# A change to a kernel

A Trainium2 kernel in raw Bass. Each change is traced through the code before it is run; then its result is given, and at the end why.

## The inputs

From the reference program:

~~~python
D_MODEL = 1024
BATCH = 1
SEQ = 256
DEPTH = 2
DEC_BATCH = 8
DEC_SEQ = 4
PAST_LEN = 1024
PAGE_SIZE = 128
HEAD_DIM = 64
A_HEADS = 6
A_BRANCHES = ((128, 1), (512, 4), (2048, 16))
A_MAX_WINDOW = 2048
B_HEADS = 10
B_KV_HEADS = 2
B_BLOCK = 256
B_TOPK = 3
Q_CHUNK = 128
C_WIDTH = 512
C_GROUP = 16
C_GROUPS = C_WIDTH // C_GROUP
C_STATE = 64
D_HEADS = 8
D_Q_LORA = 256
D_KV_LORA = 128
D_NOPE = 64
D_ROPE = 32
D_VDIM = 64
ROPE_THETA = 10000.0
P_HEADS = 8
P_NKEYS = 128
P_EXPERTS = P_NKEYS * P_NKEYS
P_DKEY = 256
P_TOPK = 16
P_CHUNK = 256
EPS = 1e-6
N_EVEN = (DEPTH + 1) // 2
N_ODD = DEPTH // 2
EVEN_IN = 3 * A_HEADS * HEAD_DIM + B_HEADS * HEAD_DIM + 2 * B_KV_HEADS * HEAD_DIM
EVEN_OUT = (A_HEADS + B_HEADS) * HEAD_DIM
ODD_IN = C_WIDTH + D_Q_LORA + D_KV_LORA + D_ROPE
ODD_OUT = C_WIDTH + D_HEADS * D_VDIM
kernel_name = 'hybrid_dilated_moba_s5_mla_peer_step'
F32 = jnp.float32
~~~

The reference program's inputs, by name, type and shape:

~~~text
x_prompt: float32 [1, 256, 1024]
x_sample: float32 [8, 4, 1024]
cache_a_k: float32 [1, 8, 1024, 6, 64]
cache_a_v: float32 [1, 8, 1024, 6, 64]
cache_b_k: float32 [1, 80, 128, 2, 64]
cache_b_v: float32 [1, 80, 128, 2, 64]
state_c_re: float32 [1, 8, 32, 64]
state_c_im: float32 [1, 8, 32, 64]
cache_d_ckv: float32 [1, 80, 128, 128]
cache_d_kpe: float32 [1, 80, 128, 32]
page_table: int32 [8, 8]
g_mix: float32 [2, 1024]
g_ffn: float32 [2, 1024]
ev_w_in: float32 [1, 1024, 2048]
ev_w_out: float32 [1, 1024, 1024]
ev_g_qa: float32 [1, 64]
ev_g_ka: float32 [1, 64]
ev_g_qb: float32 [1, 64]
ev_g_kb: float32 [1, 64]
od_w_in: float32 [1, 1024, 928]
od_w_out: float32 [1, 1024, 1024]
s5_a_re: float32 [1, 32, 64]
s5_a_im: float32 [1, 32, 64]
s5_log_dt: float32 [1, 32]
s5_b_re: float32 [1, 32, 64, 16]
s5_b_im: float32 [1, 32, 64, 16]
s5_c_re: float32 [1, 32, 16, 64]
s5_c_im: float32 [1, 32, 16, 64]
s5_d: float32 [1, 512]
s5_w_glu: float32 [1, 512, 512]
s5_b_glu: float32 [1, 512]
mla_g_cq: float32 [1, 256]
mla_g_ckv: float32 [1, 128]
mla_w_uq: float32 [1, 256, 768]
mla_w_uk: float32 [1, 128, 512]
mla_w_uv: float32 [1, 128, 512]
mla_g_qn: float32 [1, 64]
mla_g_qr: float32 [1, 32]
mla_g_kn: float32 [1, 64]
mla_g_kr: float32 [1, 32]
peer_w_q: float32 [2, 1024, 2048]
peer_k1: float32 [2, 8, 128, 128]
peer_k2: float32 [2, 8, 128, 128]
peer_u: float32 [2, 16384, 1024]
peer_v: float32 [2, 16384, 1024]
~~~

## The kernel

This version passes the check below. Parts that the changes do not touch are left out, as marked.

~~~python
import math
import numpy as np
import concourse.bass as bass
from concourse import mybir
from contextlib import ExitStack
F32 = mybir.dt.float32
F32R = mybir.dt.float32r
BF16 = mybir.dt.bfloat16
U32 = mybir.dt.uint32
I32 = mybir.dt.int32
ALU = mybir.AluOpType
ACT = mybir.ActivationFunctionType
AX = mybir.AxisListType.X
ds = bass.ds
P = 128
D = 1024
KC = D // P
SEQ, DEC_B, DEC_T = 256, 8, 4
NS = DEC_B * DEC_T
NT = SEQ + NS
TILES = ((0, P, 0), (1, P, P), (2, NS, SEQ))
PAST, PAGE = 1024, 128
PAGES = PAST // PAGE
# ... lines 24 to 33 left out
DH, DN, DR = 8, 64, 32
# ... lines 35 to 38 left out
ROWS = 32
# ... lines 40 to 63 left out
        self.region, self.size, self.at = regions[base], size, 0
    def skip_to(self, at):
        self.at = at
# ... lines 67 to 84 left out
def build(nc, I, O, stop=4):
    ctx = ExitStack()
    with ctx:
        sems = {}
        def sem(name):
            if name not in sems:
                sems[name] = ctx.enter_context(nc.semaphore(name))
            return sems[name]
# ... lines 93 to 98 left out
        def tile_at(name, shape, at, dt=F32, parts=P):
            return nc.alloc_sbuf_tensor_at(name, [parts] + shape, dt, offset=base + 4 * at)[(slice(None),) * (1 + len(shape))]
# ... lines 101 to 106 left out
        before = keep.take(NBLK, NBLK)
# ... lines 108 to 170 left out
        HID_AT, HT_AT = 5960, 3 * D
        HB = [HID_AT + k * ROWS * NT for k in range(5)]
        TAIL = HB[4]
        HID = tile_at("hidden_rows", [4, NT, ROWS], HID_AT)
        W_Q4 = [tile_at(f"w_q{n}", [KC, 512], HB[1 + n // 2] + 4096 * (n % 2)) for n in range(4)]
        KEYS2 = [tile_at(f"keys{n}", [PH, NK], HB[1 + n] + 8192) for n in range(2)]
        QT = tile_at("peer_q_t", [2 * PH, NT], HB[3])
        tops = Carver(arena, R2_0, R2_N).skip_to(HB[3] + 2 * PH * NT - R2_0)
# ... lines 179 to 186 left out
        TOPIF = tile_at("top_index", [PH, 2, TOPK], HB[2] + 1024)
        EQ = tile_at("top_equal", [PH, TOPK, TOPK], HB[2] + 1280)
        SELAB = tile_at("sel_ab", [2, PH, TOPK], HB[2] + 3328, U32)
        SELABF = tile_at("sel_ab_f", [2, PH, TOPK], HB[2] + 3584)
        ROUTE = tile_at("route", [3, 3, P], HB[2] + 3840)
        GSUM = tile_at("gate_sum", [PH], HB[2] + 4992)
        U_AT = [TAIL, TAIL + D, TAIL + 2 * D, HT_AT]
        HIGH_AT = [TAIL + 3 * D, TAIL + 4 * D, HB[2]]
        HR_AT = TAIL + 5 * D
        US = [tile_at(f"u_slot{n}", [D], at) for n, at in enumerate(U_AT)]
        ULOW = [tile_at(f"u_low{n}", [D], at, F32R) for n, at in enumerate(U_AT)]
        UHIGH = [tile_at(f"u_high{n}", [D], at, F32R) for n, at in enumerate(HIGH_AT)]
# ... lines 199 to 206 left out
        VS = [tile_at(f"v_slot{n}", [D], at) for n, at in enumerate(VS_AT)]
# ... lines 208 to 211 left out
        assert HR_AT + 4 * D + 1008 + P + 8 <= 53208
        class Row:
            def __init__(self, at, end):
                self.at, self.end = at, end
            def take(self, name, *shape, parts=P, dt=F32):
                v = tile_at(name, list(shape), self.at, dt, parts)
                self.at += (int(np.prod(shape)) + 7) // 8 * 8
                assert self.at <= self.end, (name, self.at, self.end)
                return v
        E = [tile_at(f"s5_turns{hf}", [2, SG2, SEQ], HB[hf]) for hf in range(2)]
        E_TMP = tile_at("s5_turns_tmp", [2, SG2, P], HB[2])
        BSC_TMP = tile_at("s5_b_tmp", [2, SCH, 32], HB[2] + 8192)
        BBD = tile_at("s5_b", [2, SCH, 32], HB[1] + 8192)
        lat = Row(HB[0] + 4096, HB[1])
        UT = lat.take("s5_in", 4, NT)
        Z2 = lat.take("z2", 3, CQ + CKV + DR)
        CQT = lat.take("cq_t", 2, NT)
        kpp1_at = lat.at
        SQL = lat.take("latent_squares", 416)
        BSC = tile_at("s5_b_scaled", [2, SCH, 32], HB[0] + 8192)
        KPP1 = tile_at("kpe_pages1", [PAGES, P], kpp1_at)
        ckp_at = kpp1_at + PAGES * P
        assert ckp_at <= HB[0] + 8192
        CKP = tile_at("ckv_pages", [7, PAGES, 2 * P], ckp_at)
        CKP_OF = (1, 2, 3, 4, 5, 6, 0, 1)
        W_OUTAB = tile_at("w_out1", [2, KC, 512], ckp_at + 3 * PAGES * 2 * P)
        heads = Row(HB[1] + 4096, HB[2])
        S_D = heads.take("mla_scores", 2, 512)
        P_D = heads.take("mla_probs", 2, 512)
        PT_D = heads.take("mla_probs_t", 2, 4, P)
        O1 = heads.take("mla_out", 3, 512)
        TBLD = heads.take("mla_mask", 384)
        XR = tile_at("s5_turned", [2, SG2, SEQ], HB[1] + 4096)
        W_IN1 = tile_at("w_in1", [KC, ODD_IN], HB[2])
        sq = Row(HB[2], R2_0 + 3264)
        SQH = sq.take("qk_squares", 1280)
        RTT = sq.take("rope_tmp", 4, DH, DR // 2)
        BU = tile_at("s5_states", [2, SG2, NT], HB[2])
        assert ckp_at + 5 * PAGES * 2 * P <= HB[2] and HB[2] + 2 * SG2 * NT <= R2_0 + 3264
        small = Row(HB[0], HB[0] + 4096)
        S_SD = small.take("mla_sample_scores", PAST + NS)
        PT_SD = small.take("mla_sample_probs_t", PAGES + 1, P)
        CT = small.take("mla_sample_ct", DH, NS)
        QABS = small.take("q_abs", DEC_B, DH, DEC_T)
        KPEN = small.take("kpe_new", NS, parts=DR)
        TBLDN = small.take("mask_new", 2, NS)
        RKN = small.take("key_scale_new", DH, DEC_T)
        RKNX = small.take("key_scale_new_x", NS)
        OSD = small.take("mla_sample_out", P)
        mid = Row(R2_0 + 3264, R2_0 + 15552)
        OT1 = tile_at("out_t", [KC, NT], mid.at)
        Q = mid.take("mla_q", 3, DH, DQK)
        SGM = tile_at("glu_gate", [4, NT], mid.at)
        T12 = [tile_at("s5_tmp0", [SG2, SEQ], mid.at)]
        KCAT = mid.take("mla_k", 2, DH, DQK)
        ZG = tile_at("glu_in", [4, NT], mid.at)
        KR = mid.take("mla_k_raw", 3, 512)
        T12 += [tile_at("s5_tmp1", [SG2, SEQ], mid.at)]
# ... lines 270 to 277 stand in the diff
        S0 = end.take("s5_state", 2, SCH, DEC_B)
        DSKIP = end.take("s5_skip", 4)
        BGLU = end.take("glu_bias", 4)
        S5P = tile_at("s5_par", [24, SCH], HB[3] + 8192)
        end = Row(HB[3] + 8192 + 24 * SCH, RING_0)
        ST8 = end.take("sums", 3, 32)
        ST8I = end.take("roots", 3, 32)
        BT = end.take("s5_b_t", 2, 4, P)
        STMP = end.take("s5_sample_tmp", 4, SG2, DEC_B)
        LASTP = end.take("s5_last_prompt", 2, SCH)
        LASTS = end.take("s5_last_sample", 2, SCH, DEC_B)
        CKT = end.take("ckv_t", NT)
        QPE = end.take("q_rope", DEC_B, DH, DEC_T)
        QG = end.take("q_gained", DH, NS, parts=DN)
        r3 = Carver(arena, RING_0, RING_N)
        HTOK1 = r3.take(3, D)
        GROW = r3.take(CQ + CKV + DR)
        GQN = r3.take(DN)
        GQR = r3.take(DR)
        GKN = r3.take(DN)
        GKNP = r3.take(1, parts=DN)
        COS = r3.take(3, DR // 2)
        SIN = r3.take(3, DR // 2)
        W_UK = r3.take(512)
        W_UV = r3.take(512)
        W_UKT = r3.take(DH, P, parts=DN)
        W_GLU = r3.take(4, 512)
        r3 = Carver(arena, RING_0, RING_N)
        RK = r3.take(2, PAST)
        SUMW = r3.take(4, DH * DEC_T)
        KPP0 = r3.take(PAGES, P)
        KPP = (KPP0, KPP1)
        r3.skip_to(0)
        W_UQ = r3.take(2, DH * DQK)
        RT = r3.take(4, DH, DR // 2)
        DB, AB = banks[0:4], banks[4:8]
        d_full, d_free, a_full, a_free = (sem(n) for n in ("dve_bank_full", "dve_bank_free", "act_bank_full", "act_bank_free"))
        block = ctx.enter_context(nc.Block())
        def live(n):
            return stop >= n
        def pages_of(queue, dst, src, b, name, first=0, count=PAGES):
            for j in range(count):
                at = b * PAGES + first + j
                page = queue.value_load(pages[0:1, at:at + 1], min_val=0, max_val=src.shape[0] - 1)
                queue.dma_start(dst[:, j, :], src[ds(page, 1), :, :].rearrange("a p n -> (a p) n")).then_inc(sem(name), 16)
        @block.sync
        def _(sp):
            nst = [0]
            def load(out, in_, name):
                sp.dma_start(out, in_).then_inc(sem(name), 16)
            def store(out, in_):
                sp.dma_start(out, in_).then_inc(sem("stored"), 16)
                nst[0] += 16
            load(X[:, 0, :], I["x_prompt"][0:P, :], "x_loaded0")
            load(ident, I["ident"], "ident_loaded")
            load(X[:, 1, :], I["x_prompt"][P:SEQ, :], "x_loaded1")
            load(gain, I["gain"], "gain_loaded")
            load(X[0:NS, 2, :], I["x_sample"], "x_loaded2")
# ... lines 336 to 358 left out
            pages_of(sp, KVS[1], I["pool_kv"], 1, "kvb_loaded1")
# ... lines 360 to 364 left out
            pages_of(sp, KVS[3], I["pool_kv"], 3, "kvb_loaded3")
# ... lines 366 to 369 left out
            for b in (5, 7):
                sp.wait_ge(sem("sample0_done"), b // 2)
                pages_of(sp, KVS[b % 4], I["pool_kv"], b, f"kvb_loaded{b % 4}")
# ... lines 373 to 397 left out
            if live(3):
# ... lines 399 to 406 left out
                load(W_UK, I["mla_w_uk"], "odd_small_loaded")
# ... lines 408 to 424 left out
                for k, n in enumerate(("c_re", "c_im")):
                    store(O[f"{n}_prompt"], LASTP[:, k, :])
                    store(O[f"{n}_sample"], LASTS[:, k, :, :])
                for b in range(3):
                    pages_of(sp, CKP[:, CKP_OF[b]], I["pool_ckv"], b, "ckp0_loaded")
                sp.wait_ge(sem("y_ready"), 4)
                load(TBLDN, I["tbldn"], "tbldn_loaded")
                for b in (4, 5, 6):
                    pages_of(sp, CKP[:, CKP_OF[b]], I["pool_ckv"], b, "ckp1_loaded")
                sp.wait_ge(sem("pages_used"), 1)
                pages_of(sp, CKP[:, CKP_OF[7]], I["pool_ckv"], 7, "ckp1_loaded", 0, PAGES // 2)
                sp.wait_ge(sem("pages_used"), 4)
                load(W_OUTAB[:, 0], I["od_w_out"][:, :, 0:512], "w_out1_loaded0")
                sp.wait_ge(sem("pages_used"), 6)
                load(W_OUTAB[:, 1], I["od_w_out"][:, :, 512:D], "w_out1_loaded1")
            if live(4):
                peer_loads(1)
            for n, t in enumerate((2, 0, 1)):
                sp.wait_ge(sem("x_tile_updated"), 9 + n + 1)
                if t < 2:
                    store(O["y_prompt"][t * P:t * P + P, :], X[:, t, :])
                else:
                    store(O["y_sample"], X[0:NS, t, :])
            sp.wait_ge(sem("stored"), nst[0])
        @block.gpsimd
        def _(pool):
            pool.wait_ge(sem("pages_loaded"), 16)
            pool.wait_ge(sem("heads_normed"), 3)
            pages_of(pool, KVS[0], I["pool_kv"], 0, "kvb_loaded0")
            pool.wait_ge(sem("q_spread"), 1)
            pages_of(pool, KVS[2], I["pool_kv"], 2, "kvb_loaded2")
            for b in (4, 6):
                pool.wait_ge(sem("sample0_done"), b // 2)
                pages_of(pool, KVS[b % 4], I["pool_kv"], b, f"kvb_loaded{b % 4}")
            v_rows = I["peer_v"].rearrange("l a b d -> (l a b) d")
            def peer(l):
                for e in range(POOL_ROWS):
                    pool.wait_ge(sem("u_high"), l * NK + e + 1)
                    pool.tensor_tensor(ULOW[e % 4], US[e % 4], UHIGH[high_slot(e)].bitcast(F32), ALU.subtract).then_inc(sem("u_split_by_pool"), 1)
                pool.wait_ge(sem("rows_ready"), l + 1)
                n = 0
                for g in GROUPS:
                    for t in group_tokens(g):
                        if n < NVS:
                            pool.wait_ge(sem("hidden_full"), l * NK + VS_FREE[n])
                        else:
                            pool.wait_ge(sem("v_used"), l * NGR + (n - NVS) // 4 + 1)
                        pool.indirect_dma_start(out=VS[n % NVS], out_offset=None, in_=v_rows,
                                                in_offset=bass.IndirectOffsetOnAxis(ap=IDX[:, t:t + 1], axis=0)).then_inc(sem(f"v_loaded{n % NVS}"), 16)
                        n += 1
            if live(2):
                peer(0)
            if live(3):
                pool.wait_ge(sem("qk_ready"), 3)
                for b in range(4):
                    pages_of(pool, KPP[0][DR * b:DR * b + DR], I["pool_kpe"], b, "kpp_loaded0")
                pool.wait_ge(sem("s5_bt_ready"), 2)
                n = 0
# ... lines 483 to 493 stand in the diff
                    pages_of(pool, KPP[1][DR * (b - 4):DR * (b - 3)], I["pool_kpe"], b, "kpp_loaded1")
                pool.wait_ge(sem("pages_used"), 1)
                pages_of(pool, CKP[:, CKP_OF[7], PAGES // 2:], I["pool_ckv"], 7, "ckp1_loaded_by_pool", PAGES // 2, PAGES // 2)
            if live(4):
                peer(1)
        @block.tensor
        def _(pe):
            nd, na = [0], [0]
            def to_dve():
                if nd[0] >= 4:
                    pe.wait_ge(d_free, nd[0] - 3)
                nd[0] += 1
                return DB[(nd[0] - 1) % 4]
            def to_act():
                if na[0] >= 4:
                    pe.wait_ge(a_free, na[0] - 3)
                na[0] += 1
                return AB[(na[0] - 1) % 4]
            def mm(out, pairs):
                for n, (lhsT, rhs) in enumerate(pairs):
                    ins = pe.matmul(out, lhsT, rhs, start=(n == 0), stop=(n == len(pairs) - 1))
                return ins
            def norm(k):
                for t, rows, _ in TILES:
                    pe.wait_ge(sem("h_tok_ready"), 3 * k + t + 1)
                    for c in range(2):
                        bank = to_dve()
                        for j in range(4):
                            src = HTOK[0:rows, t, (4 * c + j) * P:(4 * c + j + 1) * P]
                            ins = pe.transpose(bank[:, j * P:j * P + rows], src, ident[0:rows, 0:rows])
                        ins.then_inc(d_full, 1)
            def prompt_attention(units, name, q_of, k_of, v_of, probs, pt):
                def scores(u):
                    pair, qt = u
                    nk = P * (qt + 1)
                    bank = to_dve()
                    for hh in range(2):
                        h = 2 * pair + hh
                        ins = pe.matmul(bank[:, hh * nk:hh * nk + nk], q_of(h, qt), k_of(h, nk), start=True, stop=True)
                    ins.then_inc(d_full, 1)
                def turn(n, u):
                    pair, qt = u
                    pe.wait_ge(sem(name + "_probs"), n + 1)
                    bank = to_act()
                    for hh in range(2):
                        for kt in range(qt + 1):
                            ins = pe.transpose(bank[:, (hh * (qt + 1) + kt) * P:(hh * (qt + 1) + kt + 1) * P],
                                               probs[:, n % 2, (hh * (qt + 1) + kt) * P:(hh * (qt + 1) + kt + 1) * P], ident)
                    ins.then_inc(a_full, 1)
                def values(n, u):
                    pair, qt = u
                    pe.wait_ge(sem(name + "_pt"), n + 1)
                    bank = to_dve()
                    for hh in range(2):
                        ins = mm(bank[:, hh * HD:hh * HD + HD],
                                 [(pt[:, n % 2, hh * (qt + 1) + kt, :], v_of(2 * pair + hh, kt)) for kt in range(qt + 1)])
                    ins.then_inc(d_full, 1)
# ... lines 551 to 557 left out
            def turn_tokens(src, t, rows, c0, c1, signal_ring):
                for c in range(c0, c1, 4):
# ... lines 560 to 562 left out
                    ins.then_inc(a_full if signal_ring is to_act else d_full, 1)
            def out_projection(l, OT):
# ... lines 565 to 569 left out
                def prompt_half(t, n):
                    bank = to_dve()
                    mm(bank[:, :], [(OT[:, c, t * P:t * P + P], columns(c, 512 * n, 512)) for c in range(KC)]).then_inc(d_full, 1)
                def turn(t):
                    rows = TILES[t][1]
                    pe.wait_ge(sem("h_tok_ready"), 3 * (2 * l + 1) + t + 1)
                    for c in range(2):
# ... lines 577 to 580 left out
                        ins.then_inc(d_full, 1)
# ... lines 582 to 587 left out
                for c in range(KC):
                    for g in range(4):
                        ins = pe.matmul(bank[NS * g:NS * g + NS, 0:256], OT[:, c, SEQ:NT], columns(c, 256 * g, 256), start=(c == 0), stop=(c == KC - 1),
                                        skip_group_check=True)
                ins.then_inc(d_full, 1)
                turn(1)
                turn(2)
            def peer(l):
                pe.wait_ge(sem("h_ready"), 6 * (2 * l + 2))
                def quad_scores(c):
                    pe.wait_ge(sem(f"keys_loaded{c // 2}"), 16 * (l + 1))
                    pe.wait_ge(sem("peer_q_ready"), 16 * l + 4 * (c + 1))
                    for t in range(2):
# ... lines 601 to 604 left out
                        ins.then_inc(d_full, 1)
                for m in range(2 * PH):
                    if m % 4 == 0:
                        pe.wait_ge(sem(f"w_q_loaded{m // 4}"), 16 * (l + 1))
                    bank = to_act()
                    mm(bank[:, 0:NT], [(W_Q4[m // 4][:, c, m % 4 * P:m % 4 * P + P], HT[:, c, :]) for c in range(KC)]).then_inc(a_full, 1)
# ... lines 611 to 617 left out
                ins.then_inc(d_full, 1)
                def turn_route(t):
# ... lines 620 to 628 left out
                    ins.then_inc(d_full, 1)
# ... lines 630 to 650 left out
                def clear(bank):
                    pe.matmul(bank[:, :], ZEROS, X[:, 1, 0:512], start=True, stop=False, skip_group_check=True)
# ... lines 653 to 662 left out
                def pick(q):
# ... lines 664 to 667 left out
                    for i, t in enumerate(group_tokens(GROUPS[q])):
# ... lines 669 to 671 left out
                def values(q):
# ... lines 673 to 681 left out
                    if kind == "sample":
                        for i in range(4):
                            w = WZ[:, 4 * (q % 4) + i, 31 - (4 * j + i):63 - (4 * j + i)]
                            for g in range(4):
                                ins = pe.matmul(banks[4][32 * g:32 * g + 32, 0:256], w, VS[(4 * q + i) % NVS][:, 256 * g:256 * g + 256],
                                                start=False, stop=False, skip_group_check=True)
                    else:
                        for h in range(2):
                            for i in range(4):
                                ins = pe.matmul(banks[6 - 2 * kind + h][32 * i:32 * i + 32, :], WZ[:, 4 * (q % 4) + i, 31 - j:63 - j],
                                                VS[(4 * q + i) % NVS][:, 512 * h:512 * h + 512], start=False, stop=False, skip_group_check=True)
# ... lines 693 to 706 left out
            for t in range(2):
                pe.wait_ge(sem(f"x_loaded{t}"), 16)
                for c in range(2):
# ... lines 710 to 712 left out
                    ins.then_inc(d_full, 1)
            for t in range(2):
                pe.wait_ge(sem("h_ready"), 2 * (t + 1))
                for n in range(4):
                    pe.wait_ge(sem(f"w_in0_loaded{n}"), 16)
                    bank = to_act()
                    mm(bank[:, :], [(HT[:, c, t * P:t * P + P], W_IN0[:, c, 512 * n:512 * n + 512]) for c in range(KC)]).then_inc(a_full, 1)
                if t == 0:
                    pe.wait_ge(sem("h_tok_ready"), 3)
                    for c in range(2):
# ... lines 723 to 725 left out
                        ins.then_inc(d_full, 1)
            pe.wait_ge(sem("h_ready"), 6)
            bank = to_act()
            for c in range(KC):
                for g in range(4):
                    ins = pe.matmul(bank[NS * g:NS * g + NS, :], HT[:, c, SEQ:NT], W_IN0[:, c, 512 * g:512 * g + 512], start=(c == 0), stop=(c == KC - 1),
                                    skip_group_check=True)
            ins.then_inc(a_full, 1)
# ... lines 734 to 736 left out
            for t, rows, a in TILES:
                pe.wait_ge(sem("heads_normed"), t + 1)
                for c in range(NORMED // 4):
                    bank = to_act()
# ... lines 741 to 743 left out
                    ins.then_inc(a_full, 1)
# ... lines 745 to 755 left out
            for t in range(2):
                turn_tokens(lambda c: O0[:, t, c * P:c * P + P], t, P, 0, 8, to_act)
            def sample_scores(kind, r):
                if kind == "a":
                    pe.wait_ge(sem("ka_loaded"), 4 * 16 * (r + 1))
                    for lo, hi in ((0, 512), (512, AK)):
# ... lines 762 to 767 left out
                        ins.then_inc(d_full, 1)
                else:
                    for i in range(2):
                        pe.wait_ge(sem(f"kvb_loaded{2 * (r % 2) + i}"), 16 * PAGES * (r // 2 + 1))
                    for c in range(2):
# ... lines 773 to 776 left out
                        ins.then_inc(d_full, 1)
                    bank = to_dve()
                    pe.matmul(bank[:, 0:NS], QBB[:, 2 * r:2 * r + 2, :].rearrange("p b e -> p (b e)"), KNB, start=True, stop=True).then_inc(d_full, 1)
            def sample_gate(r):
                pe.wait_ge(sem("gate_ready"), r + 1)
                bank = to_dve()
                pe.matmul(bank[:, 0:NBLK], group, GATE, start=True, stop=True).then_inc(d_full, 1)
            def sample_turn(n, kind):
                pe.wait_ge(sem("sample0_exp"), n + 1)
                chunks = AKC if kind == "a" else PAGES
                for c0 in range(0, chunks + 1, 4):
                    bank = to_act()
# ... lines 789 to 791 left out
                    ins.then_inc(a_full, 1)
            def sample_values(n, kind, r):
# ... lines 794 to 805 left out
                ins.then_inc(d_full, 1)
# ... lines 807 to 818 left out
                ins.then_inc(d_full, 1)
# ... lines 820 to 830 left out
            if live(2):
                peer(0)
            def odd():
                norm(2)
                pe.wait_ge(sem("h_ready"), 18)
                pe.wait_ge(sem("w_in1_loaded"), 16)
                for t in range(2):
                    bank = to_act()
                    mm(bank[:, 0:416], [(HT[:, c, t * P:t * P + P], W_IN1[:, c, 512:928]) for c in range(KC)]).then_inc(a_full, 1)
                bank = to_act()
                for c in range(KC):
                    for g in range(4):
                        ins = pe.matmul(bank[NS * g:NS * g + NS, 0:104], HT[:, c, SEQ:NT], W_IN1[:, c, 512 + 104 * g:616 + 104 * g], start=(c == 0), stop=(c == KC - 1),
                                        skip_group_check=True)
                ins.then_inc(a_full, 1)
                for m in range(4):
                    bank = to_act()
                    mm(bank[:, 0:NT], [(W_IN1[:, c, m * P:m * P + P], HT[:, c, :]) for c in range(KC)]).then_inc(a_full, 1)
                for t, rows, a in TILES:
                    pe.wait_ge(sem("latents_ready"), t + 1)
                    bank = to_dve()
                    for j in range(3):
                        ins = pe.transpose(bank[:, j * P:j * P + rows], Z2[0:rows, t, j * P:j * P + P], ident[0:rows, 0:rows])
                    ins.then_inc(d_full, 1)
                pe.wait_ge(sem("latents_turned"), 3)
                pe.wait_ge(sem("w_uq_loaded"), 16)
                pe.wait_ge(sem("odd_small_loaded"), 16 * 16)
                for t, rows, a in TILES:
                    for n in range(2):
                        bank = to_act()
                        mm(bank[0:rows, 0:384], [(CQT[:, c, a:a + rows], W_UQ[:, c, 384 * n:384 * n + 384]) for c in range(2)]).then_inc(a_full, 1)
                    for w in (W_UK, W_UV):
                        bank = to_act()
                        pe.matmul(bank[0:rows, :], CKT[:, a:a + rows], w, start=True, stop=True).then_inc(a_full, 1)
                for t, rows, a in TILES:
                    pe.wait_ge(sem("qk_ready"), t + 1)
                    for src in (Q, KCAT):
                        if src is KCAT and t == 2:
                            continue
                        for c in range(2):
                            bank = to_act()
                            for j in range(4):
                                ins = pe.transpose(bank[0:DQK, j * P:j * P + rows], src[0:rows, t, 4 * c + j, :], ident[0:rows, 0:rows])
                            ins.then_inc(a_full, 1)
                pe.wait_ge(sem("qct_ready"), 10)
                units = [(p, qt) for p in range(4) for qt in range(2)]
                prompt_attention(units, "prompt1", lambda h, qt: QCT[:, h, qt * P:qt * P + P], lambda h, nk: KCT[:, h, 0:nk],
                                 lambda h, kt: VD[:, kt, h * HD:h * HD + HD], P_D, PT_D)
                pe.wait_ge(sem("prompt1_done"), 8)
                for t in range(2):
                    turn_tokens(lambda c: O1[:, t, c * P:c * P + P], t, P, 0, 4, to_act)
                pe.wait_ge(sem("s5_b_scaled"), 1)
                for k in range(2):
                    bank = to_act()
                    for j in range(4):
                        ins = pe.transpose(bank[:, j * P:j * P + P], BSC[:, k, 4 * j:4 * j + 4, :].rearrange("p s c -> p (s c)"), ident)
                    ins.then_inc(a_full, 1)
# ... lines 888 to 913 stand in the diff
                        for k in range(2):
                            bank = to_act()
                            pe.matmul(bank[:, 0:NT], BT[rows, k, s // 4, :], UT[rows, s // 4, :], start=True, stop=True).then_inc(a_full, 1)
                    key_norms(hf)
                    pe.wait_ge(sem("states_ready"), hf + 1)
                    for c in range(2 * hf, 2 * hf + 2):
                        bank = to_dve()
                        for q in range(4):
                            s = 4 * c + q
                            rows = slice(32 * q, 32 * q + 32)
                            ins = mm(bank[rows, 0:NT], [(CBD[:, k, s, :], BU[:, k, s % SG2, :]) for k in range(2)])
                        ins.then_inc(d_full, 1)
                pe.wait_ge(sem("zg_ready"), 4)
                for m in range(4):
                    bank = to_act()
                    mm(bank[:, 0:NT], [(W_GLU[:, c, m * P:m * P + P], ZG[:, c, :]) for c in range(4)]).then_inc(a_full, 1)
                pe.wait_ge(sem("qg_ready"), 1)
                bank = to_dve()
                for h in range(DH):
                    ins = pe.matmul(bank[:, h * NS:h * NS + NS], W_UKT[:, h, :], QG[:, h, :], start=True, stop=True)
                ins.then_inc(d_full, 1)
                pe.wait_ge(sem("qabs_ready"), 1)
                for r in range(2):
                    slot = CKP_OF[4 * r:4 * r + 4]
                    pe.wait_ge(sem(f"ckp{r}_loaded"), 16 * (3 * PAGES + r * PAGES // 2))
                    pe.wait_ge(sem(f"ckp{r}_loaded_by_pool"), 16 * (PAGES - r * PAGES // 2))
                    pe.wait_ge(sem(f"kpp_loaded{r}"), 4 * 16 * PAGES)
                    for lat in (True, False):
                        for c in range(2):
                            bank = to_dve()
                            for i in range(4):
                                R = slice(0, P) if lat else slice(DR * i, DR * i + DR)
                                q = (QABS if lat else QPE)[R, 4 * r + i, :, :].rearrange("p h t -> p (h t)")
                                key = CKP[:, slot[i], 4 * c:4 * c + 4, 0:P] if lat else KPP[r][R, 4 * c:4 * c + 4, :]
                                ins = pe.matmul(bank[32 * i:32 * i + 32, :].rearrange("p (j n) -> p j n", n=P), q, key, start=True, stop=True)
                            ins.then_inc(d_full, 1)
                    bank = to_dve()
                    B = slice(4 * r, 4 * r + 4)
                    pe.matmul(bank[:, 0:NS], QABS[:, B].rearrange("p b h t -> p (b h t)"), CKT[:, SEQ:NT], start=True, stop=True)
                    pe.matmul(bank[:, NS:2 * NS], QPE[0:DR, B].rearrange("p b h t -> p (b h t)"), KPEN, start=True, stop=True)
                    for i in range(4):
                        ins = pe.matmul(bank[32 * i:32 * i + 32, 2 * NS:3 * NS], RKN[0:NS, :, :].rearrange("p h t -> p (h t)"), ident[0:NS, 0:NS], start=True, stop=True)
                    ins.then_inc(d_full, 1)
                    pe.wait_ge(sem("sd_exp"), r + 1)
                    for c0 in range(0, PAGES + 1, 4):
                        bank = to_act()
                        for c in range(c0, min(c0 + 4, PAGES + 1)):
                            w = P if c < PAGES else NS
                            ins = pe.transpose(bank[0:w, (c - c0) * P:(c - c0 + 1) * P], S_SD[:, c * P:c * P + w], ident)
                        ins.then_inc(a_full, 1)
                    pe.wait_ge(sem("sd_pt"), 3 * (r + 1))
                    bank = to_dve()
                    for i in range(4):
                        rows = slice(32 * i, 32 * i + 32)
                        ins = mm(bank[rows, 0:P], [(PT_SD[:, k, rows], CKP[:, slot[i], k, P:2 * P]) for k in range(PAGES)]
                                 + [(PT_SD[0:NS, PAGES, rows], Z2[0:NS, 2, CQ:CQ + CKV])])
                        ins.then_inc(sem("pages_used"), 1)
                    pe.wait_ge(sem("pages_used"), 4 * (r + 1))
                    pe.nop().then_inc(d_full, 1)
                    pe.wait_ge(sem("osd_ready"), r + 1)
                    bank = to_dve()
                    pe.transpose(bank[:, 0:P], OSD, ident).then_inc(d_full, 1)
# ... lines 976 to 979 left out
                ins.then_inc(d_full, 1)
                pe.wait_ge(sem("o1_sample_ready"), 1)
                turn_tokens(lambda c: S_SD[0:NS, c * P:c * P + P], 2, NS, 0, 4, to_act)
# ... lines 983 to 988 left out
        def _(act):
            nf, chain, done = [0], [0], {}
            def full():
                act.wait_ge(a_full, nf[0] + 1)
                nf[0] += 1
                return AB[(nf[0] - 1) % 4]
            def link(ins):
                chain[0] += 1
                ins.then_inc(sem("act_step"), 1)
                act.wait_ge(sem("act_step"), chain[0])
            def copy_out(out, src, name):
                link(act.copy(out, src))
                act.nop().then_inc(a_free, 1)
                act.nop().then_inc(sem(name), 1)
            def norm(k):
# ... lines 1004 to 1008 left out
                for t, rows, _ in TILES:
                    if k == 0:
                        act.wait_ge(sem(f"x_loaded{t}"), 16)
                    ins = act.activation(tok[0:rows, t, :], X[0:rows, t, :], ACT.Square, accum_out=ss[0:rows, t:t + 1])
# ... lines 1013 to 1015 left out
            def tile_norms(l):
                act.activation(unused, pcol, ACT.Sqrt)
                for t, rows, _ in TILES:
                    act.wait_ge(sem("x_tile_updated"), 6 * l + t + 1)
                    ins = act.activation(HTOK[0:rows, t, :], X[0:rows, t, :], ACT.Square, accum_out=ss[0:rows, t:t + 1])
# ... lines 1021 to 1071 left out
            for t in range(2):
                for n in range(4):
                    link(act.activation(Z[:, t, 512 * n:512 * n + 512], full()[:, :], ACT.Copy, scale=rinv[:, t:t + 1]))
                    act.nop().then_inc(a_free, 1)
                    act.nop().then_inc(sem("z_ready"), 1)
# ... lines 1077 to 1081 left out
            act.nop().then_inc(a_free, 1)
            act.nop().then_inc(sem("z_ready"), 4)
# ... lines 1084 to 1094 left out
            for n in range(len(SUNITS) + 1):
                if n >= 1:
                    chunks = AKC if SUNITS[n - 1][0] == "a" else PAGES
                    for c0 in range(0, chunks + 1, 4):
# ... lines 1099 to 1104 left out
                        act.nop().then_inc(a_free, 1)
                    act.nop().then_inc(sem("sample0_pt"), 1)
                if n < len(SUNITS):
                    width = (AK if SUNITS[n][0] == "a" else PAST) + NS
                    act.wait_ge(sem("sample0_scores"), n + 1)
                    act.activation(SS_[:, n % 2, 0:width], SS_[:, n % 2, 0:width], ACT.Exp, bias=MX1[:, n % 2:n % 2 + 1],
                                   accum_out=SUM1[:, n % 2:n % 2 + 1]).then_inc(sem("sample0_exp"), 1)
            act.wait_ge(sem("ot0_sample"), 1)
            act.nop().then_inc(sem("ot_ready0"), 1)
            if live(2):
                peer(0)
            act.wait_ge(sem("s5_par_loaded"), 16)
            act.activation(S5P[:, 3, :], S5P[:, 2, :], ACT.Exp).then_inc(sem("s5_dt"), 1)
            act.wait_ge(sem("s5_angles"), 1)
            act.activation(S5P[:, 7, :], S5P[:, 4, :], ACT.Exp).then_inc(sem("s5_mag"), 1)
            act.activation(S5P[:, 8, :], S5P[:, 6, :], ACT.Sin).then_inc(sem("s5_mag"), 1)
            act.activation(S5P[:, 9, :], S5P[:, 5, :], ACT.Sin).then_inc(sem("s5_mag"), 1)
            def odd():
                norm(2)
                act.wait_ge(sem("odd_small_loaded"), 16 * 16)
                for t, rows, a in TILES:
                    if t < 2:
                        copy_out(Z2[:, t, :], full()[:, 0:416], "z2_ready")
                bank = full()
                for g in range(4):
                    link(act.copy(Z2[0:NS, 2, 104 * g:104 * g + 104], bank[NS * g:NS * g + NS, 0:104]))
                act.nop().then_inc(a_free, 1)
                act.nop().then_inc(sem("z2_ready"), 1)
                for m in range(4):
                    copy_out(UT[:, m, :], full()[:, 0:NT], "ut_ready")
                    if m < 3:
                        rows = TILES[m][1]
                        act.wait_ge(sem("latent_var"), m + 1)
                        act.activation(ST8I[0:rows, m, 0:3], ST8[0:rows, m, 0:3], ACT.Sqrt).then_inc(sem("latent_rinv"), 1)
                for t, rows, a in TILES:
                    for n in range(2):
                        copy_out(Q[0:rows, t, 4 * n:4 * n + 4, :].rearrange("p a b -> p (a b)"), full()[0:rows, 0:384], "qkv_ready")
                    copy_out(KR[0:rows, t, :], full()[0:rows, :], "qkv_ready")
                    copy_out(VD[0:rows, t, :], full()[0:rows, :], "qkv_ready")
                    act.wait_ge(sem("qk_var"), t + 1)
                    act.activation(ST8I[0:rows, t, 0:24], ST8[0:rows, t, 0:24], ACT.Sqrt).then_inc(sem("qk_rinv"), 1)
                for t, rows, a in TILES:
                    for dst in (QCT, KCT):
                        if dst is KCT and t == 2:
                            continue
                        for c in range(2):
                            copy_out(dst[:, 4 * c:4 * c + 4, a:a + rows], full()[0:DQK, :].rearrange("p (j n) -> p j n", n=P)[:, :, 0:rows], "qct_ready")
                units = [(p, qt) for p in range(4) for qt in range(2)]
                exps_prompt(units, "prompt1", S_D, P_D, SCALE_D)
                for t in range(2):
                    copy_out(OT1[:, 4:8, t * P:t * P + P], full()[:, :].rearrange("p (j n) -> p j n", n=P), "ot1_prompt")
                for k in range(2):
                    copy_out(BT[:, k, :, :].rearrange("p a b -> p (a b)"), full()[:, :], "s5_bt_ready")
                for hf in range(2):
                    if hf == 1:
                        act.wait_ge(sem("y_ready"), 2)
                    for s in range(SG2):
                        for k in range(2):
# ... lines 1163 to 1171 stand in the diff
                for m in range(4):
                    act.activation(ZG[:, m, :], Y[:, m, :], ACT.Gelu_apprx_tanh).then_inc(sem("zg_ready"), 1)
                for m in range(4):
                    bank = full()
                    link(act.activation(SGM[:, m, :], bank[:, 0:NT], ACT.Sigmoid, bias=BGLU[:, m:m + 1]))
                    act.nop().then_inc(a_free, 1)
                    act.nop().then_inc(sem("sgm_ready"), 1)
                act.wait_ge(sem("key_vars"), 2)
                act.activation(RK, RK, ACT.Sqrt).then_inc(sem("key_roots"), 1)
                for r in range(2):
                    act.wait_ge(sem("sd_scores"), r + 1)
                    act.activation(S_SD, S_SD, ACT.Exp, bias=MX1[:, 0:1], scale=SCALE_D, accum_out=SUM1[:, 0:1]).then_inc(sem("sd_exp"), 1)
                    for c0 in range(0, PAGES + 1, 4):
                        bank = full()
                        if c0 < PAGES:
                            link(act.copy(PT_SD[:, c0:c0 + 4, :].rearrange("p a b -> p (a b)"), bank[:, :]))
                        else:
                            link(act.copy(PT_SD[0:NS, PAGES, :], bank[0:NS, 0:P]))
                        act.nop().then_inc(a_free, 1)
                        act.nop().then_inc(sem("sd_pt"), 1)
                act.wait_ge(sem("qabs_ready"), 1)
                bank = full()
                link(act.copy(OT1[:, 4:8, SEQ:NT], bank[:, :].rearrange("p (j n) -> p j n", n=P)[:, :, 0:NS]))
                act.nop().then_inc(a_free, 1)
                act.wait_ge(sem("oc_ready"), 4)
                act.nop().then_inc(sem("ot_ready1"), 1)
            if live(3):
                odd()
            if live(4):
                peer(1)
        @block.vector
        def _(dve):
            nf, chain = [0], [0]
            def full():
                dve.wait_ge(d_full, nf[0] + 1)
                nf[0] += 1
                return DB[(nf[0] - 1) % 4]
            def free():
                dve.nop().then_inc(d_free, 1)
            def step(ins):
                chain[0] += 1
                ins.then_inc(sem("dve_step"), 1)
            def settle():
                dve.wait_ge(sem("dve_step"), chain[0])
            def link(ins):
                step(ins)
                settle()
            def say(name, n=1):
                dve.nop().then_inc(sem(name), n)
            def TT(out, a, b, op):
                link(dve.tensor_tensor(out, a, b, op))
            def TS(out, a, s1, s2, op0, op1=None):
                link(dve.tensor_scalar(out, a, s1, s2, op0, op1) if op1 is not None else dve.tensor_scalar(out, a, s1, None, op0))
            def STT(out, a, s, b, op0, op1):
                link(dve.scalar_tensor_tensor(out=out, in0=a, scalar=s, in1=b, op0=op0, op1=op1))
            def norm(k):
                dve.wait_ge(sem("squares_ready"), 3 * (k + 1))
# ... lines 1229 to 1385 left out
            def peer(l):
# ... lines 1387 to 1456 left out
                def weights(q):
# ... lines 1458 to 1460 left out
                    for i, t in enumerate(toks):
# ... lines 1462 to 1598 left out
            def sample_second(n, kind, r):
                dve.wait_ge(sem("sample0_exp"), n + 1)
                total = SUM1[:, n % 2:n % 2 + 1]
                link(dve.reciprocal(total, total))
                w = 3 * P if kind == "a" else P
                bank = full()
                TS(OS_[:, 0:w], bank[:, 0:w], total, None, ALU.mult)
# ... lines 1606 to 1631 left out
            def odd():
# ... lines 1633 to 1636 left out
                for t, rows, a in TILES:
# ... lines 1638 to 1640 left out
                    for k, (lo, hi) in enumerate(spans):
                        step(dve.tensor_reduce(ST8[R, t, k:k + 1], SQL[R, lo:hi], AX, ALU.add))
                    settle()
                    for k, (lo, hi) in enumerate(spans):
# ... lines 1645 to 1648 left out
                    for k, (lo, hi) in enumerate(spans):
# ... lines 1650 to 1699 left out
                link(dve.memset(SUMW, 0.0))
                for h in range(DH):
                    step(dve.memset(SUMW[HD * (h % 2):HD * (h % 2) + HD, h // 2, DEC_T * h:DEC_T * h + DEC_T], 1.0))
# ... lines 1703 to 1801 left out
def lay_out(x):
# ... lines 1803 to 1836 left out
    a["pool_ckv"] = c(np.concatenate([ck.transpose(0, 2, 1), ck], 2))
# ... lines 1838 to 1931 left out
    ins = {n: nc.dram_tensor(f"in_{n}", a.shape, mybir.dt.from_np(a.dtype), kind="ExternalInput").ap() for n, a in arrays.items()}
# ... lines 1933 to 1942 left out
~~~

## The check

Each version is built for the chip and then run in the instruction-level simulator with its race detector on. The run must end, and the outputs must be finite and agree with the reference within bounds. A version can fail by a data race, a semaphore race, a deadlock, NaN or inf, wrong values, a read of memory that it has not written, or a refusal by the build. The simulator fills memory that was never written with NaN and refuses most reads of bytes that still belong to an earlier tile.

## Change 1, to the kernel above

~~~diff
--- before.py
+++ after.py
@@ -270,8 +270,8 @@
         QCT = mid.take("mla_q_t", DH, NT, parts=DQK)
         Y = tile_at("s5_out", [4, NT], mid.at)
         VD = mid.take("mla_v", 3, 512)
-        KSQ = tile_at("key_squared", [2, 512], mid.at)
-        PGB = tile_at("key_pages", [2, 4, P], mid.at + 1024)
+        KSQ = [tile_at(f"key_squared{n}", [512], at) for n, at in enumerate((kpp1_at + 416, HB[0] + 8192, HB[0] + 8704, HB[1] + 8192))]
+        PGB = tile_at("key_pages", [4, 4, P], mid.at)
         KCT = mid.take("mla_k_t", DH, SEQ, parts=DQK)
         CBD = mid.take("s5_c", 2, SCH, 32)
         end = Row(R2_0 + 15552, HB[3] + 8192)
@@ -483,11 +483,12 @@
                 for r in range(2):
                     for c in range(2):
                         for b in range(4 * r, 4 * r + 4):
-                            if n >= 2:
-                                pool.wait_ge(sem("key_squares"), 4 * (n - 1))
-                            pages_of(pool, PGB[:, n % 2], I["pool_ckv"][:, :, 0:P], b, f"latents_loaded{n % 2}", 4 * c, 4)
+                            if n >= 4:
+                                pool.wait_ge(sem("key_squares"), 16 * (n // 4 - 1) + 12 + n % 4 + 1)
+                            pages_of(pool, PGB[:, n % 4], I["pool_ckv"][:, :, 0:P], b, f"latents_loaded{n % 4}", 4 * c, 4)
                             n += 1
                 pool.wait_ge(sem("states_ready"), 2)
+                pool.wait_ge(sem("key_squares_used"), 64)
                 pages_of(pool, CKP[:, CKP_OF[3]], I["pool_ckv"], 3, "ckp0_loaded_by_pool")
                 pool.wait_ge(sem("y_ready"), 4)
                 for b in range(4, DEC_B):
@@ -888,26 +889,24 @@
                 pe.wait_ge(sem("s5_bt_ready"), 2)
                 pe.wait_ge(sem("sum_weights_ready"), 1)
                 def key_norms(r):
-                    total = None
-                    for n in range(33):
-                        if n < 32:
-                            c, i, m = n // 16, n // 4 % 4, n % 4
-                            if m == 0:
-                                k = 8 * r + 4 * c + i
-                                pe.wait_ge(sem(f"latents_loaded{k % 2}"), 64 * (k // 2 + 1))
-                            bank = to_act()
-                            ins = pe.matmul(bank[:, :], W_UK[:, m * P:m * P + P], PGB[:, k % 2, :, :].rearrange("p j n -> p (j n)"), start=True, stop=True)
-                            ins.then_inc(a_full, 1)
-                        if n >= 1:
-                            i, m = (n - 1) // 4 % 4, (n - 1) % 4
-                            if (n - 1) % 16 == 0:
+                    for c in range(2):
+                        done = 32 * r + 16 * c
+                        for m in range(5):
+                            if m < 4:
+                                for i in range(4):
+                                    if m == 0:
+                                        pe.wait_ge(sem(f"latents_loaded{i}"), 64 * (2 * r + c + 1))
+                                    bank = to_act()
+                                    pe.matmul(bank[:, :], W_UK[:, m * P:m * P + P], PGB[:, i, :, :].rearrange("p j n -> p (j n)"), start=True, stop=True).then_inc(a_full, 1)
+                            if m == 1:
                                 total = to_dve()
-                            pe.wait_ge(sem("key_squares"), 32 * r + n)
-                            ins = pe.matmul(total[32 * i:32 * i + 32, :], SUMW[:, m, :], KSQ[:, (n - 1) % 2, :], start=(m == 0), stop=(m == 3))
-                            ins.then_inc(sem("key_squares_used"), 1)
-                            if n % 16 == 0:
-                                pe.wait_ge(sem("key_squares_used"), 32 * r + n)
-                                pe.nop().then_inc(d_full, 1)
+                            if m >= 1:
+                                for i in range(4):
+                                    pe.wait_ge(sem("key_squares"), done + 4 * (m - 1) + i + 1)
+                                    pe.matmul(total[32 * i:32 * i + 32, :], SUMW[:, m - 1, :], KSQ[i], start=(m == 1), stop=(m == 4),
+                                              skip_group_check=True).then_inc(sem("key_squares_used"), 1)
+                        pe.wait_ge(sem("key_squares_used"), done + 16)
+                        pe.nop().then_inc(d_full, 1)
                 for hf in range(2):
                     for s in range(SG2 * hf, SG2 * hf + SG2):
                         rows = slice(32 * (s % 4), 32 * (s % 4) + 32)
@@ -1163,9 +1162,9 @@
                             copy_out(BU[:, k, s, :], full()[:, 0:NT], "bu_ready")
                     for n in range(32 * hf, 32 * hf + 32):
                         bank = full()
-                        if n >= 2:
-                            act.wait_ge(sem("key_squares_used"), n - 1)
-                        link(act.activation(KSQ[:, n % 2, :], bank[:, :], ACT.Square))
+                        if n >= 4:
+                            act.wait_ge(sem("key_squares_used"), n - 3)
+                        link(act.activation(KSQ[n % 4], bank[:, :], ACT.Square))
                         act.nop().then_inc(a_free, 1)
                         act.nop().then_inc(sem("key_squares"), 1)
                 act.wait_ge(sem("y_ready"), 4)
~~~

### Trace

1. The hunks in order.
 - Tiles: `KSQ` goes from one [2, 512] tile at `mid.at` to four [512] tiles at `kpp1_at + 416`, `HB[0] + 8192`, `HB[0] + 8704` and `HB[1] + 8192`. `PGB` goes from [2, 4, P] at `mid.at + 1024` to [4, 4, P] at `mid.at`.
 - Pool queue: the latent loads use four slots and `latents_loaded0..3`, with a new reuse wait on `key_squares`. A wait on `key_squares_used` 64 comes before the `CKP` load of b=3.
 - PE: `key_norms` runs m outside i, and four sums are open in one `total` bank, with `skip_group_check`.
 - ACT: the squares rotate over four `KSQ` tiles, with wait `n - 3`.

2. Addresses in words. `HB[0]` = 5960, the stride is 32·288 = 9216, so `HB[1]` = 15176 and `HB[2]` = 24392. `lat` starts at 10056: `UT` 1152 → 11208, `Z2` 1248 → 12456, `CQT` 576 → 13032 = `kpp1_at`, and `SQL` 13032–13448. `KPP1` is 13032–14056, so `ckp_at` = 14056. The four `KSQ` tiles are 13448–13960, 14152–14664, 14664–15176 and 23368–23880. Tile 0 begins exactly where `SQL` ends, and tile 2 ends where `E[1]` begins.

3. Do tiles 1 and 2 destroy live `BSC`? With 32 groups × 64 states, SCH = 16, so `BSC` is 14152–15176 and is wholly covered. The printed reader is the PE transpose after `s5_b_scaled`. ACT takes both resulting banks with `full()` into `BT` before its `for hf` loop. The transpose increments `a_full` on completion, and PE matmuls complete in order, so the reads precede the first square.

4. Tile 3 lies over `BBD` (23368–24392) and over `O1`. `heads` starts at 19272: `S_D` → 20296, `P_D` → 21320, `PT_D` → 22344, `O1` → 23880. So tile 3 is `O1[:, 2]`, while `turn_tokens` reads only t = 0, 1 and the sample output goes through `S_SD`. `XR` is 19272 + 4096 = 23368, ending where tile 3 starts. The uses of `BBD` are left out; what prints is that the scaled copy is announced by `s5_b_scaled`, which PE and then ACT are behind.

5. Later owners of those bytes. `CKP` slots are 2048 words from 14056.
 - Tiles 1 and 2 lie in slot 0 (14056–16104), which is b=6. SP loads it after `y_ready` 4.
 - Tile 0 lies in `KPP1`, which the pool queue loads after `y_ready` 4.
 - PE reaches the second half's Y matmuls only after its own wait for `key_squares_used` 64, so `y_ready` 4 follows every sum.
 - Tile 3 lies in slot 4 (22248–24296), b=3, loaded before `y_ready`. Here `pool.wait_ge(sem("key_squares_used"), 64)` closes the hole.
 - SP's b = 0, 1, 2 use slots 1–3, 16104–22248, which touch no `KSQ` tile.

6. `PGB` bytes: 4·4·128 = 2048 words at `mid.at`; `KCT` there is 8·256 = 2048. So `PGB` ends where `CBD` begins, and starts where `VD` ends. The first two slots now cover the part formerly held by `KSQ`, and DMA may land before any square. Could prompt scores still read `KCT`? The pool queue waits `s5_bt_ready` 2, which follows ACT's copies of the `BSC` transposes, issued on PE after all prompt scores. The reads are finished.

7. Pool waits. n = 8r + 4c + i, slot i. n=0..3 load freely. n=4 needs 16·0+12+0+1 = 13 squares; the last matmul reading slot 0 is m=3, i=0, local index 12, square count 13. n=7 needs 16. n=9 (block 2, i=1) needs 16+12+2 = 30, and index 16+13 is the thirtieth. n=15 needs 32+16 = 48. All match. PE's wait is 64·(2r+c+1): 64, 128, 192, 256 per slot, at four pages of 16 per load. Can a later load satisfy an earlier wait? Load g+1 starts only after a square that follows PE's wait for load g, so no; full totals are awaited, as DMA counting requires.

8. ACT and PE by hand. m=0 issues n=0..3 into four ACT banks once free. Squares 0..3 need no slot wait. m=1 issues n=4..7, each after the square four earlier frees a bank. Then `total = to_dve()`, and sums 0..3 wait for squares 1..4. ACT's n=4 waits for used 1, n=7 for used 4: all come from instructions PE issues without needing square 4. m=2 then needs squares 4..7 for its banks, which now run. At m=4 only sums 12..15 run, needing squares 13..16. Block two's n=16 waits for used 13, and n=32 for used 29; both are already produced. The last, n=63, waits for used 60. There is no cycle. Slot n%4 equals i because every block holds 16 squares, and the sums run in the same order as the squares.

9. The wait removed with the old loop was the one-square-late sum; its replacement is `done + 4 * (m - 1) + i + 1`. For r=1, c=1, m=4, i=3: 48+12+3+1 = 64, the final square. The closing wait `done + 16` is 16, 32, 48, 64 before each `d_full` nop, so completion rather than dispatch is signalled. Two DVE banks per half, in the same order as before.

10. Four groups open in one bank: does one's start flag destroy another's partial sum? The Trainium skill's PSUM page says clearing acts on the bank by the 32-partition quadrants written, and groups in different quadrants are independent. `total[32*i:32*i+32, :]` is exactly one quadrant; `start=(m == 1)` fires once per quadrant, and the width is 512 fp32, one bank. DVE gets the bank after all sixteen. The sample projection uses the same interleaving with the same check skipped, and the rule itself supports it.

11. Operand legality: `SUMW[:, m - 1, :]` is [128, 32], indices 0..3; `KSQ[i]` is [128, 512] in SBUF. ACT writes it from PSUM. `total` is bound at m=1 before use. Results stay at row 32i for sequence 4r+i.

12. The pool's added wait for 64: could PE's `key_norms(1)` depend on something behind it? Its latents were all issued earlier, and its other partners are ACT and DVE. The b=3 pages are needed only later, first in the page scores. No loop forms.

13. Weighing: no fault appears. The riskiest new access is `KSQ[3]` under slot 4 of `CKP`, closed by the wait for 64 sums; the remaining doubt is the unseen use of `BBD`. The forecast is that the version will run to the end with matching outputs.

Verdict before the run: it passes the check (chance of passing: 87 in 100).

### Result

The version passed the check. It also gave the right result on a Trainium2 chip.

## Why change 1 passed

A near version failed with a data race:

~~~text
RaceCondition: Single-core race (core 0)
WRITE(ckv_pages_104) without proper synchronization with prior op READ(key_squared3_139) which is PE instruction #5624, but this WRITE is only synchronized with PE instructions through #5600. The current op is SDMA packets on SWDGE queue 0 (qPoolDynamic) engines 0,1,2,3,4,5,6,7,8,9,10,11,12,13,14,15 (#420 on engine 0).
[cut]
~~~

From that version to this one:

~~~diff
--- before.py
+++ after.py
@@ -489,4 +489,5 @@
                             n += 1
                 pool.wait_ge(sem("states_ready"), 2)
+                pool.wait_ge(sem("key_squares_used"), 64)
                 pages_of(pool, CKP[:, CKP_OF[3]], I["pool_ckv"], 3, "ckp0_loaded_by_pool")
                 pool.wait_ge(sem("y_ready"), 4)
~~~

The weak place is the new home of `KSQ[3]`. It starts at `HB[1] + 8192`, word 23368, and ends at 23880. `CKP` starts at 14056 with 2048 words a slot, and `CKP_OF[3]` is 4, so b=3 lands in 22248–24296 and overwrites that tile.

The pool queue issues this load before its wait on `y_ready` 4. The line that signals `states_ready` is not printed. PE waits for it only after issuing the sums, and by the message the waits before this load order PE only through #5600, so they do not order PE's last reads of `KSQ`. The added `pool.wait_ge(sem("key_squares_used"), 64)` does: each of the 64 sum matmuls carries its own increment, so the full count means that every read has completed.

The near version differs by that one line. Its message names the pair: the `ckv_pages_104` write on qPoolDynamic against PE's read of `key_squared3_139`, #5624, with ordering only through #5600.

The other overlapping loads wait for `y_ready` 4. PE issues the last output matmuls only after `pe.wait_ge(sem("key_squares_used"), done + 16)`, which is 64.

The four sums open in `total` sit in separate 32-partition quadrants. By the Trainium skill's PSUM page a starting matmul clears bits only in the quadrants it writes. The rule that decides the case comes from the code and the message: an asynchronous load must be ordered after the last reader of its bytes.

The trace in hindsight. The forecast was right. Step 5 decided it: it placed `KSQ[3]` inside slot 4 and named the wait for 64 that the near version lacks. The recounted addresses, the pool waits 13, 16, 30 and 48, and the ACT waits 1, 4, 13, 29 and 60 all hold.

Step 4 rested on left-out uses of `BBD`, and step 3 on an `SCH` of 16 whose definition is not printed. The simulator pass leaves no reported race on those bytes; it does not by itself settle the chip, where the result was also right.

To carry over. When a scratch tile is moved onto bytes that a later DMA fills, work out the slot in words and check that the issuing queue waits for the tile's last reader, rather than for another event that merely comes late.
